# A change to a kernel

A Trainium2 kernel in Tile. Each change is traced through the code before it is run; then its result is given, and at the end why.

## The inputs

From the reference program:

~~~python
D_MODEL = 1024
BATCH = 1
SEQ = 1024
DEPTH = 2
DEC_BATCH = 8
DEC_SEQ = 16
PAST_LEN = 1024
CHUNK = 64
HEAD_DIM = 64
SB_WIDTH = D_MODEL // 2
N_SB_HEADS = SB_WIDTH // HEAD_DIM
CONV_CH = D_MODEL - SB_WIDTH
CONV_WIDTH = 31
CONV_STATE = CONV_WIDTH - 1
N_C_HEADS = D_MODEL // HEAD_DIM
C_WIDTH = N_C_HEADS * HEAD_DIM
LEFT_CHUNKS = 8
BAND_PAST = LEFT_CHUNKS * CHUNK
REL_CLIP = 128
N_REL = 2 * REL_CLIP + 1
D_FF = 4 * D_MODEL
Q_BLOCK = 128
N_AB = (DEPTH + 1) // 2
N_C = DEPTH // 2
AB_IN = 3 * SB_WIDTH + 2 * CONV_CH
C_IN = 3 * C_WIDTH
RMS_EPS = 1e-6
LN_EPS = 1e-5
kernel_name = 'hybrid_streaming_sb_conv_chunkband_step'
_drawn_inputs = setup_inputs
def setup_inputs(seed: int = 0) -> dict:
    key = jax.random.key(seed)
    ks = jax.random.split(key, 24)
    f32 = jnp.float32
    nrm = lambda k, shape, scale: jax.random.normal(k, shape, f32) * scale
    c_win = min(BAND_PAST, PAST_LEN)
    return {
        'x_prompt': nrm(ks[0], (BATCH, SEQ, D_MODEL), 1.0),
        'x_sample': nrm(ks[1], (DEC_BATCH, DEC_SEQ, D_MODEL), 1.0),
        'cache_sb_k': nrm(ks[2], (N_AB, DEC_BATCH, PAST_LEN, N_SB_HEADS, HEAD_DIM), 1.0),
        'cache_sb_v': nrm(ks[3], (N_AB, DEC_BATCH, PAST_LEN, N_SB_HEADS, HEAD_DIM), 1.0),
        'cache_conv': nrm(ks[4], (N_AB, DEC_BATCH, CONV_STATE, CONV_CH), 0.5),
        'cache_band_k': nrm(ks[5], (N_C, DEC_BATCH, c_win, N_C_HEADS, HEAD_DIM), 1.0),
        'cache_band_v': nrm(ks[6], (N_C, DEC_BATCH, c_win, N_C_HEADS, HEAD_DIM), 1.0),
        'norm_mix': 1.0 + nrm(ks[7], (DEPTH, D_MODEL), 0.02),
        'norm_ffn': 1.0 + nrm(ks[8], (DEPTH, D_MODEL), 0.02),
        'norm_final': 1.0 + nrm(ks[9], (D_MODEL,), 0.02),
        'w_in_ab': nrm(ks[10], (N_AB, D_MODEL, AB_IN), D_MODEL ** -0.5),
        'w_out_ab': nrm(ks[11], (N_AB, SB_WIDTH + CONV_CH, D_MODEL), (SB_WIDTH + CONV_CH) ** -0.5),
        'dw_w': nrm(ks[12], (N_AB, CONV_WIDTH, CONV_CH), CONV_WIDTH ** -0.5),
        'dw_b': nrm(ks[13], (N_AB, CONV_CH), 0.02),
        'conv_ln_g': 1.0 + nrm(ks[14], (N_AB, CONV_CH), 0.02),
        'conv_ln_b': nrm(ks[15], (N_AB, CONV_CH), 0.02),
        'w_in_c': nrm(ks[16], (N_C, D_MODEL, C_IN), D_MODEL ** -0.5),
        'w_out_c': nrm(ks[17], (N_C, C_WIDTH, D_MODEL), C_WIDTH ** -0.5),
        'rel_bias': nrm(ks[18], (N_C, N_C_HEADS, N_REL), 0.5),
        'w_up': nrm(ks[19], (DEPTH, D_MODEL, D_FF), D_MODEL ** -0.5),
        'w_down': nrm(ks[20], (DEPTH, D_FF, D_MODEL), D_FF ** -0.5),
    }
def setup_inputs(seed=0):
    import zlib
    import numpy as np
    out = dict(_drawn_inputs(seed))
    spreads = {}
    factors = {'norm_final': 23.077,
     'dw_b': 3.184,
     'conv_ln_g': 18.354,
     'conv_ln_b': 17.067,
     'cache_sb_k': 11.651,
     'cache_band_k': 10.507,
     'norm_ffn': 5.084,
     'rel_bias': 18.222,
     'cache_band_v': 3.116}
    for name, (base, spread) in spreads.items():
        noise = np.random.default_rng([zlib.crc32(name.encode()), seed]).standard_normal(out[name].shape)
        drawn = base * np.exp(spread * noise) if base else spread * noise
        out[name] = __import__('jax').numpy.asarray(drawn.astype(out[name].dtype))
    for name, factor in factors.items():
        out[name] = (out[name] * factor).astype(out[name].dtype)
    return out
~~~

## The kernel

This version passes the check below. Parts that the changes do not touch are left out, as marked.

~~~python
from contextlib import ExitStack
import concourse.bass as bass
import concourse.tile as tile
from concourse import mybir
from concourse.masks import make_identity
from concourse._compat import with_exitstack
F32 = mybir.dt.float32
F32R = mybir.dt.float32r
AF = mybir.ActivationFunctionType
ALU = mybir.AluOpType
PSUM = bass.MemoryType.PSUM
DRAM = bass.MemoryType.DRAM
P = 128
D = 1024
KC = 8
T = 1152
TP = 1024
TAPS = (26, 36, 38, 24)
G = 384
NG = 3
# ... lines 21 to 26 left out
UP = CW - 1 + TP
US = CW - 1 + 16
UW = UP + 8 * US
# ... lines 30 to 32 left out
NS = slice(TP, T)
# ... lines 34 to 37 left out
class Step:
    def __init__(self, pe, go, dve=0.0, name=None, after=None, lag=0.0):
        self.pe, self.go, self.dve, self.name, self.after, self.lag = pe, go, dve, name, after, lag
# ... lines 41 to 48 left out
        for n, steps in enumerate(lists):
# ... lines 50 to 82 left out
    def tile(self, shape, dtype, tag, name):
        return self.pool.tile(shape, dtype, tag=tag, name=name, bufs=self.bufs.get(tag, 1))
# ... lines 85 to 87 left out
    def tile(self, shape, dtype, tag, name):
        return self.pool.tile([P, self.n], dtype, self.tag, name)[:, :shape[1]]
@with_exitstack
def tile_trunk(ctx, tc, ins, outs):
# ... lines 92 to 97 left out
    put = nc.gpsimd.dma_start
# ... lines 99 to 104 left out
    dram = ctx.enter_context(tc.tile_pool(name="dram", bufs=1, space=DRAM))
# ... lines 106 to 114 left out
    for t, n in ((norms, "norms"), (dw, "dw"), (cvec, "cvec")):
        (nc.scalar.dma_start if n == "norms" else put)(t, ins[n])
# ... lines 117 to 120 left out
    for i in range(2):
        mv = mask1[:, i, :].rearrange("p (b t) -> p b t", t=16)
        nc.gpsimd.affine_select(mv, mv, pattern=[[-16, 4], [0, 16]], compare_op=ALU.is_ge, fill=NEG, base=0,
                                channel_multiplier=1)
        nc.gpsimd.affine_select(mv, mv, pattern=[[16, 4], [0, 16]], compare_op=ALU.is_ge, fill=NEG, base=15,
                                channel_multiplier=-1)
        if i == 0:
            nc.gpsimd.affine_select(mv, mv, pattern=[[-16, 4], [-1, 16]], compare_op=ALU.is_gt, fill=NEG, base=0,
                                    channel_multiplier=1)
    for b in range(4):
        for i in range(2):
            put(masks[32 * b + 16 * i:32 * b + 16 * i + 16, :, 64:128], mask1[16 * b:16 * b + 16])
    cat_d = [dram.tile([KC, P, T], F32, name=f"cat_d{l}") for l in range(2)]
    x_d = dram.tile([P, KC, T], F32, name="x_d")
    xm_d = [dram.tile([P, KC, T], F32, name=f"xm_d{l}") for l in range(2)]
    xr_d = [dram.tile([KC, P, T], F32, name=f"xr_d{l}") for l in range(2)]
    hb_d = [dram.tile([7, NF // 2, P, TH], F32, name=f"hb_d{l}") for l in range(2)]
    hs_d = [dram.tile([NF // 4, P, 3, 2, 2, P], F32, name=f"hs_d{l}") for l in range(2)]
    def split(hi, lo, src):
        ACT(hi, src, AF.Copy)
        return tt(lo, src, f(hi), ALU.subtract)
# ... lines 142 to 146 left out
    def load_split(src, pl, name, n=512, st=None, hl=None):
# ... lines 148 to 151 left out
        split(hl[:, 0, :n], hl[:, 1, :n], st[:, :n])
        return hl
    def load_w(src, name, ks, pl=None):
        got = {}
        for half in range(2):
            mine = [k for k in ks if k // 4 == half]
            if mine:
                lo, n = min(mine), max(mine) - min(mine) + 1
                hl = load_split(src[:, lo * P:(lo + n) * P], pl or sp, f"{name}_{half}", n * P)
                got.update({k: (hl, (k - lo) * P) for k in mine})
        return got
    def dense(ps, w, act, g, ks, per=12):
        todo = [(k, a, b) for k in ks for a, b in SPLIT]
        def some(i):
            def go():
                for n in range(i, min(i + per, len(todo))):
                    k, a, b = todo[n]
                    hl, at = w()[k]
                    mm(ps()[:, :G], hl[:, a, at:at + P], act[g][k // 4][b][:, k % 4, :], start=n == 0,
                       stop=n == len(todo) - 1)
            return go
        return [Step(min(per, len(todo) - i) * G * PASS, some(i)) for i in range(0, len(todo), per)]
    def place(c, i, dtype, name):
        return hpool.tile([P, T], dtype, tag=f"a{c}{i}", name=f"{name}_{c}{i}")
    class Part:
        def __init__(self, tiles, g, half, i, name):
            self.tiles, self.g, self.half, self.i, self.name = tiles, g, half, i, name
        def __getitem__(self, at):
# ... lines 180 to 183 left out
            return self.tiles[key][rows, self.g * G:self.g * G + G][:, cols]
# ... lines 185 to 188 left out
    def new_hs(name):
        return [[new_h(g, half, name) for half in range(2)] for g in range(NG)]
    def rstd_of(r, pl, acc, scale, eps, name, pin=lambda ins: ins, cnt=NG):
# ... lines 192 to 215 left out
    def add_square(acc, x, pl, name):
        sq = pl.tile([P, G], F32, tag="t1" if acc is not None else "acc", name=f"sq_{name}")
# ... lines 218 to 228 left out
    def chunk_steps(n, got, ahead, h, ks, evac, name, depth=1, per=12):
        steps = [Step(0.0, lambda: [ahead(n + d) for d in range(depth + 1)], 1200.0)]
        for g in range(NG):
# ... lines 232 to 237 left out
            steps.append(Step(0.0, lambda g=g, ps=ps: evac(ps(), g), 470.0))
        return steps
    def halves_steps(n, got, ahead, h, ks, evac, name):
        early, late = [Step(0.0, lambda: [ahead(n + d) for d in range(2)], 1200.0)], []
        for g in range(NG):
# ... lines 243 to 249 left out
            late += [two, Step(0.0, lambda g=g, ps=ps: evac(ps(), g), 470.0)]
        return early, late
    def chunks_steps(ns, got, ahead, h, ks, evac, name, depth=1):
        steps = [Step(0.0, lambda: [ahead(n) for n in range(ns[0], ns[-1] + depth + 1)])]
        for g in range(NG):
            for n in ns:
# ... lines 256 to 261 left out
                steps.append(Step(0.0, lambda n=n, g=g, ps=ps: evac(n, ps(), g), 470.0))
        return steps
    def expand(qs, kd, kl, q, k):
        for i in range(2):
            own = slice(64 * i, 64 * i + 64)
            oth = slice(64 - 64 * i, 128 - 64 * i)
# ... lines 268 to 273 left out
    class Cat:
        def __init__(self, layer, p, pl, direct=None):
            self.layer, self.p, self.pl, self.direct = layer, p, pl, direct
        def put(self, piece, rows, c0, n):
            if self.direct is None:
                put(cat_d[self.layer][self.p, rows, c0:c0 + n], piece[rows, :n])
                return
            at = c0
            while at < c0 + n:
                g = at // G
                m = min(c0 + n, g * G + G) - at
                hi, lo = (x[rows, self.p % 4, at - g * G:at - g * G + m] for x in self.direct[g][self.p // 4])
                split(hi, lo, piece[rows, at - c0:at - c0 + m])
                at += m
    def weigh_steps(vs, ends, wk, cat, i, t, blocks, name, scored):
# ... lines 289 to 309 left out
        def finish():
            own = slice(64 * i, 64 * i + 64)
# ... lines 312 to 315 left out
            for e in range(2):
                cols = slice(e * P, e * P + P)
                dst, rows = (piece, slice(0, 64)) if one and e == 0 else (tmp, slice(64, 128))
                ACT(dst[own, cols], av[rows, cols], AF.Identity, bias=ends()[rows, i, 2 * t + e:2 * t + e + 1])
            prior["weights"] = tt(piece[own, one:], av[0:64, one:256], tmp[own, one:], ALU.add)
            cat.put(piece, own, t * 256, 256)
# ... lines 322 to 326 left out
        def turns(gi):
            return Step(tcost(gi), lambda: turn(gi), 0.0, f"turn{name}{gi}", None if gi else scored, 4500)
# ... lines 329 to 333 left out
        return ([turns(gi) for gi in range(last + 1)]
                + [Step(sum(pcost(gi) for gi in range(last + 1)), prods, 330.0, f"out{name}", f"turn{name}{last}", lag)])
    def split_weigh_steps(vs, wk, cat, i, t, blocks, name, scored):
# ... lines 337 to 348 left out
        def turn(gi):
# ... lines 350 to 356 left out
            split(wh[:, :used], wl[:, :used], tp[:, :used])
# ... lines 358 to 367 left out
        def finish():
            own = slice(64 * i, 64 * i + 64)
# ... lines 370 to 374 left out
            cat.put(piece, own, t * 256, 256)
# ... lines 376 to 382 left out
        def turns(gi):
            return Step(tcost(gi), lambda: turn(gi), dcost(gi), f"turn{name}{gi}", None if gi else scored, 4500)
        lag = 4500 if cat.layer == 0 else 2500
        def prods(gi):
            if gi < last:
                return Step(pcost(gi), lambda: prod(gi), 0.0, None, f"turn{name}{gi}", lag)
            return Step(pcost(gi), lambda: (prod(gi), finish()), 330.0, f"out{name}", f"turn{name}{gi}", lag)
        steps = [turns(0)]
# ... lines 391 to 397 left out
    def sample_caches(layer, p, pl):
# ... lines 399 to 401 left out
        for bg in range(2):
            if layer == 0:
                for c in range(4):
                    srcs["k", bg, c] = ins["sb_k"][p, bg * 4:bg * 4 + 4, :, c * 256:(c + 1) * 256]
            else:
                srcs["k", bg, 0] = ins["band_k"][p, bg * 2:bg * 2 + 2]
        for bg in range(2):
            for c in range(4 if layer == 0 else 1):
                srcs["v", bg, c] = ins["sb_v" if layer == 0 else "band_v"][p, bg, :, c * wide:(c + 1) * wide]
# ... lines 411 to 426 left out
    def sample_steps(layer, p, bg, s, wk, load, soft, cs):
# ... lines 428 to 433 left out
        def queries():
            for i in range(2):
                own = slice(64 * i, 64 * i + 64)
                src = s["qn"][own, bg * 64:bg * 64 + 64].rearrange("p (b q) -> p b q", q=16)
                ACT(qb[own].rearrange("p (b h q) -> p b h q", h=2, q=16)[:, :, i], src, AF.Copy)
        def keys(c):
# ... lines 440 to 443 left out
            for b in range(4):
                own = slice(32 * b, 32 * b + 32)
# ... lines 446 to 465 left out
        def prod(k4):
# ... lines 467 to 469 left out
            for j in range(4):
                v = load("v", bg, (4 * k4 + j) // nv)
                for b in range(4):
                    own = slice(32 * b, 32 * b + 32)
# ... lines 474 to 484 left out
        return ([Step(100.0, queries, 0.0, f"q{name}")]
                + [Step(1300.0 * nz / nk, lambda c=c: keys(c), 0.0, None, f"q{name}", 3000) for c in range(nk)],
                [Step(215.0, new_keys, 2700.0 if layer == 0 else 1600.0, f"new{name}")],
                [Step(436.0 if k4 else 545.0, lambda k4=k4: turn(k4), 0.0, f"st{name}{k4}", f"new{name}",
                      6000 if layer == 0 else 4000) for k4 in range(nz)],
                [Step(2000.0, lambda k4=k4: prod(k4), 0.0, f"o{name}{k4}", f"st{name}{k4}", 1200) for k4 in range(nz)]
                + [Step(109.0, spread, 240.0, None, f"o{name}{nz - 1}", 1200)])
# ... lines 492 to 496 left out
    def sample_out(cat, wk, p):
        box = {}
        def cs(bg, tq):
            if bg == 0:
                box["t"] = wk.tile([P, P], F32, tag="cs", name=f"cs{cat.layer}{p}")
            for i in range(2):
                own = slice(64 * i, 64 * i + 64)
                dst = box["t"][own, bg * 64:bg * 64 + 64].rearrange("p (b q) -> p b q", q=16)
                nc.vector.tensor_copy(dst, tq[own, 0:P].rearrange("p (b h q) -> p b h q", h=2, q=16)[:, :, i])
            if bg == 1:
                cat.put(box["t"], slice(0, P), TP, P)
        return cs
    def pipeline(jobs, carry):
        steps = []
        for first, second, tail in jobs:
            h = (len(carry) + 1) // 2
            steps += [first] + carry[:h] + [second] + carry[h:]
            carry = tail
        return steps, carry
    def mixer0():
        with ExitStack() as st:
            ep = Bufs(st.enter_context(pool("early0")), sg=3, kp=2)
            cp = Bufs(st.enter_context(pool("cache0")), ct=3)
            qb = ep.tile([P, P], F32, "qb", "qb0")
            nc.gpsimd.memset(qb, 0.0)
            maskd = ep.tile([P, P], F32R, "maskd", "maskd")
            unit = ep.tile([P, P], F32R, "unit", "unit")
            rp = Bufs(st.enter_context(pool("rstd0")), rv=4)
            pp = Bufs(st.enter_context(pool("pair0")), ve=2)
            wk = Bufs(st.enter_context(pool("work0")), wt=4, wts=1, cat=2)
            S = {"qb": qb}
            order = []
            for e in (0, 1):
                order += [16 + e, 12 + e]
            for p in range(4):
                mine = [p, 4 + p, 8 + p]
                if 1 <= p < 3:
                    mine[1:1] = [16 + p + 1, 12 + p + 1]
                order += mine
            ks = range(KC)
            got, ahead = weights_ahead([(ins["w_in_ab"][n], ks) for n in order], "wi")
            at = {n: i for i, n in enumerate(order)}
# ... lines 539 to 545 stand in the diff
                if g == 0:
                    assert c < 2 or tapped[c - 2] == CW
                    us[c] = cv.tile([P, UW], F32, "u", f"u{c}")
                    nc.gpsimd.memset(us[c][:, 0:CW - 1], 0.0)
                    dma(us[c][:, UP:].rearrange("p (b t) -> p b t", t=US)[:, :, 0:CW - 1], ins["conv_in"][:, c])
                for dst, src, r in u_parts(c, ps, g):
                    if g == 2:
                        ACT(dst, src, AF.Sigmoid)
                        continue
                    tt(dst, src, r, ALU.mult)
                    ACT(dst, dst, AF.Sigmoid)
                    tt(dst, dst, r, ALU.mult)
            def u_parts(c, ps, g):
                n = G if g < 2 else TP - 2 * G
                o = CW - 1 + g * G
                parts = [(us[c][:, o:o + n], ps[:, :n], rstd[g][:, :n])]
                if g == 2:
                    parts.append((us[c][:, UP:].rearrange("p (b t) -> p b t", t=US)[:, :, CW - 1:],
                                  ps[:, n:G].rearrange("p (b t) -> p b t", t=16), None))
                return parts
            def value(c, ps, g):
                for dst, src, _ in u_parts(c, ps, g):
                    tt(dst, src, dst, ALU.mult)
                if g == 2:
                    put(outs["conv_p"][c], us[c][:, TP:UP])
                    put(outs["conv_s"][c], us[c][:, UP:].rearrange("p (b t) -> p b t", t=US)[:, :, 16:])
            def tap(c, j):
                if j == 0:
                    ys[c] = cv.tile([P, T], F32, "y", f"y{c}")
                u, y = us[c], ys[c]
                wj = dw[:, c, j:j + 1]
                pairs = ((y[:, 0:TP], u[:, j:j + TP]),
                         (y[:, TP:].rearrange("p (b t) -> p b t", t=16),
                          u[:, UP:].rearrange("p (b t) -> p b t", t=US)[:, :, j:j + 16]))
                with tc.issue_after(prior["weights"].ins) if prior else ExitStack():
                    for dst, src in pairs:
                        if j == 0:
                            nc.vector.tensor_scalar(dst, src, wj, cvec[:, 0, c:c + 1], ALU.mult, ALU.add)
# ... lines 584 to 589 stand in the diff
            taps = [Step(0.0, lambda c=c, j=j: tap(c, j), 1340.0) for c in range(4) for j in range(CW)]
            def ag(c):
                return (chunk_steps(at[16 + c], got, ahead, h, ks, lambda ps, g: gate(c, ps, g), f"g{c}")
                        + chunk_steps(at[12 + c], got, ahead, h, ks, lambda ps, g: value(c, ps, g), f"a{c}"))
            def start():
                sg, kp = (ep, "sg", TP), (ep, "kp", TP + P)
                places = (((sg, 2), (sg, 2), (sg, 2), (kp, 2)),
                          ((kp, 2), ((pp, "sq", T), 3), ((pp, "sk", T), 3)),
                          (((pp, "vs", 2048), 5), ((pp, "sv", T), 3)))
                both = wk.tile([P, TP + P], F32, "sgs", "accs")
                accs.extend([both[:, :G], both[:, G:2 * G], wk.tile([P, 512], F32, "wts", "acc2")[:, :G]])
                xs = {}
                def tokens(g, i):
                    (pl, tag, w), n = places[g][i]
                    c0 = sum(m for _, m in places[g][:i])
                    t = pl.tile([P, w], F32, tag, f"x{g}{i}")[:, :n * G].rearrange("p (c t) -> p c t", c=n)
                    dma(t, ins["x"][g, :, c0:c0 + n, :])
                    xs.update({(g, c0 + c): t[:, c, :] for c in range(n)})
                def weights(n, half):
                    src = ins["w_in_ab"][order[n]][:, half * 512:half * 512 + 512]
                    st[n, half] = (src, staging(src, f"wf{n}{half}"))
                def ready(n, half):
                    src, t = st[n, half]
                    hl = None
                    if n > 1:
                        tag = ("q0", "q1", "k0", "k1")[2 * n - 4 + half]
                        hl = ep.tile([P, TP], F32R, tag, f"hf{n}{half}").rearrange("p (a t) -> p a t", a=2)
                    hl = load_split(src, sp, f"wf{n}{half}", st=t, hl=hl)
                    got.setdefault(n, {}).update({4 * half + k: (hl, k * P) for k in range(4)})
                def halves(g, half):
                    for c in range(4 * half, 4 * half + 4):
                        n0.split(xs[g, c], c, slice(g * G, g * G + G))
                def scaled():
                    for c in range(KC):
                        x = xs[2, c]
                        stt(x, x, norms[:, 0, c:c + 1], rstd[2], ALU.mult, ALU.mult)
                        split(*(t[:, c % 4, :] for t in n0.h[2][c // 4]), x)
                def squares(g):
                    for c in range(KC):
                        n0.square(xs[g, c], c, slice(g * G, g * G + G), c == 0)
# ... lines 630 to 669 left out
                n0.rows[0]()
                for n in range(3):
                    evacs[n](ps[n, 0], 0)
                ready(3, 0)
                ready(3, 1)
                sums(1, 1)
                squares(1)
                for n in (3, 2):
                    sums(n, 3 - n)
                evacs[3](ps[3, 0], 0)
                n0.rows[1]()
                squares(2)
                for n in range(3):
                    evacs[n](ps[n, 1], 1)
                sums(3, 1)
                n0.rows[2]()
                scaled()
                evacs[3](ps[3, 1], 1)
                sums(0, 2)
                sums(1, 2)
                ahead(4)
                sums(2, 2)
                for n in range(3):
                    evacs[n](ps[n, 2], 2)
                sums(3, 2)
                evacs[3](ps[3, 2], 2)
                tri = wk.tile([P, P], F32, "wn", "tri")
                nc.gpsimd.memset(tri, 0.0)
                nc.gpsimd.affine_select(tri, tri, pattern=[[-1, P]], compare_op=ALU.is_gt, fill=NEG, base=0,
                                        channel_multiplier=1)
                nc.vector.tensor_copy(maskd, tri)
                nc.vector.tensor_copy(unit, ident)
            def proj(p):
                steps = []
                for n, tag in enumerate(("sq", "sk", "sv")):
                    def evac(ps, g, n=n, tag=tag):
                        if g == 0:
                            S[tag, p] = pp.tile([P, T], F32, tag, f"{tag}0{p}")
                        if g < 2:
# ... lines 709 to 716 stand in the diff
                q, k = S["sq", p], S["sk", p]
                expand(qs, kd, kl, q, k)
                S["qn"] = pp.tile([P, P], F32, "qn", f"qn0{p}")
                S["kn"] = pp.tile([P, P], F32, "kn", f"kn0{p}")
                ACT(S["qn"], q[:, TP:], AF.Copy, scale=0.125)
                ACT(S["kn"], k[:, TP:], AF.Copy)
            def differences(p):
                v = S["sv", p]
                ends = S["ends", p] = pp.tile([P, 2, 8], F32, "ve", f"ve{p}")
                for i in range(2):
                    for rows in (slice(0, 64), slice(64, 128)):
                        ACT(ends[rows, i], v[64 * i:64 * i + 64, P - 1:TP:P], AF.Copy)
                tt(v[:, 1:TP][:, ::-1], v[:, 0:TP - 1][:, ::-1], v[:, 1:TP][:, ::-1], ALU.subtract)
                ACT(v[:, 0:1], v[:, 0:1], AF.Copy, scale=-1.0)
            def expand_v(p, g):
                v = S["sv", p]
                if g == 0:
                    differences(p)
                tp = bank(f"vt0{p}{g}")
                for i in range(3):
                    c = (3 * g + i) * P
                    nc.tensor.transpose(tp[:, i * P:(i + 1) * P], v[:, c:c + P], ident)
                n = 3 if g < 2 else 2
                ACT(vs[:, 3 * g:3 * g + n], tp[:, :n * P].rearrange("p (j h d) -> p j h d", j=n, h=2), AF.Copy)
                if g == 2:
                    S["vn"] = pp.tile([P, P], F32, "vn", f"vn0{p}")
                    ACT(S["vn"], tp[:, 2 * P:3 * P], AF.Copy)
            def stick(keep, n):
                if n < 512:
                    nc.vector.tensor_tensor_scan(keep[:, 0:n][:, ::-1], keep[:, 0:n][:, ::-1],
                                                 ones[:, 0:1].to_broadcast([P, n]), 1.0, ALU.mult, ALU.mult)
                    return
                even, odd = keep[:, 0:n:2], keep[:, 1:n:2]
                nc.vector.tensor_tensor_scan(even[:, ::-1], odd[:, ::-1], even[:, ::-1], 1.0, ALU.mult, ALU.mult)
                tt(odd[:, :n // 2 - 1], odd[:, :n // 2 - 1], even[:, 1:], ALU.mult)
            def attend(p, cat):
                def job(i, t):
                    ws = {}
                    def one(q):
                        n = (q + 1) * P
                        keep = ep.tile([P, TP], F32, "sg", f"sg{p}{i}{q}")
                        qc = slice(q * P, q * P + P)
# ... lines 759 to 777 left out
                    return (Step(cost(q0), lambda: one(q0), dcost(q0)),
                            Step(cost(q1), lambda: one(q1), dcost(q1), f"z{name}"),
                            weigh_steps(vs, lambda: S["ends", p], wk, cat, i, t, blocks, name, f"z{name}"))
                return [job(i, t) for i in range(2) for t in range(4)]
            def soft(bg, z, zn, s):
                tt(zn[:, 0:P], zn[:, 0:P], masks[:, 0, 64 - 64 * bg:192 - 64 * bg], ALU.add)
                w = wk.tile([P, TP + P], F32, "sgs", f"sgs{s['p']}{bg}")
                keep = ep.tile([P, TP + P], F32, "kp", f"kps{s['p']}{bg}")
                for src, c, n in ((zn, TP, P), (z[1], 512, 512), (z[0], 0, 512)):
                    ACT(w[:, c:c + n], src[:, :n], AF.Sigmoid)
                    ACT(keep[:, c:c + n], src[:, :n], AF.Sigmoid, scale=-1.0)
                stick(keep, TP + P)
                tt(w[:, 0:TP + P - 1], w[:, 0:TP + P - 1], keep[:, 1:TP + P], ALU.mult)
                s["w"] = w
            start()
            qs, kd, kl = ([ep.tile([P, TP], F32R, f"{n}{i}", f"{n}{i}") for i in range(2)] for n in "qkl")
            vs = pp.tile([P, 8, 2, HD], F32, "vs", "vs0")
            run(level(proj(0), taps[:TAPS[0]]))
            taps = taps[TAPS[0]:]
            carry, cat_t = [], None
            for p in range(4):
                S["p"] = p
                expand_qk(p)
                if p < 3:
                    fill = proj(p + 1)
                    if p < 2:
                        fill[10:10] = ag(p + 2)
                    n = TAPS[p + 1]
                    mix, now, taps = [], taps[:n], taps[n:]
                else:
                    cat_t = new_hs("cat0")
                    (first, fill), now = part_out(0, range(3), pp, cat_t), []
                    for s in taps:
                        s.pe = 900.0
                    mix = taps + conv_norm(lambda: (conv_pool.close(), Bufs(st.enter_context(pool("ln")), t1=3, yl=5))[1],
                                           cat_t)
                cat = Cat(0, p, wk, cat_t)
                jobs = attend(p, cat)
                body, left = pipeline(jobs[1:], jobs[0][2])
                steps = carry + [jobs[0][0]] + [Step(327.0, lambda p=p, g=g: expand_v(p, g)) for g in range(NG)]
                if p == 3:
# ... lines 819 to 825 stand in the diff
                    steps += carry
                cs = sample_out(cat, wk, p)
                load = sample_caches(0, p, cp)
                sample = two_samples(*(sample_steps(0, p, bg, S, wk, load, soft, cs) for bg in range(2)))
                run(level(merge(steps, sample, fill, mix), now))
            return cat_t
    def conv_norm(new_pool, cat_t):
        steps = []
        pools = []
        def norm(g):
            box = {}
            def load():
                if g == 0:
                    pools.append(new_pool())
                box["y"] = [pools[0].tile([P, G], F32, "yl", f"yl{g}{c}") for c in range(4)]
                for c in range(4):
                    put(box["y"][c], cat_d[0][4 + c, :, g * G:g * G + G])
            def centre():
                yl = box["y"]
                mu = bank(f"mu{g}")
                for c in range(4):
                    mm(mu[:, :G], ones, yl[c], start=c == 0, stop=c == 3)
                for c in range(4):
                    stt(yl[c], mu[:, :G], -1.0 / 512, yl[c], ALU.mult, ALU.add)
            def squares():
                yl, box["acc"] = box["y"], None
                for c in range(4):
                    box["acc"] = add_square(box["acc"], yl[c], pools[0], f"l{g}{c}")
            def scale():
                box["r"] = pools[0].tile([P, G], F32, "r", f"rl{g}")
                diag, box["rows"], _ = rstd_of(box["r"], pools[0], box["acc"], 1.0 / 512, LN_EPS, f"l{g}")
                diag(box["acc"])
            def out(c):
                y = box["y"][c]
                tt(y, y, box["r"], ALU.mult)
                s = pools[0].tile([P, G], F32, "t1", f"ls{g}{c}")
                gg, bb = cvec[:, 1, c:c + 1], cvec[:, 2, c:c + 1]
                ACT(s, y, AF.Sigmoid, bias=bb, scale=gg)
                ACT(y, y, AF.Identity, bias=bb, scale=gg)
                tt(y, y, s, ALU.mult)
                split(cat_t[g][1][0][:, c, :], cat_t[g][1][1][:, c, :], y)
            name = f"ln{g}"
            return ([Step(50.0, load, 0.0, f"l{name}"),
                     Step(2600.0, centre, 1900.0, f"c{name}", f"l{name}", 4000), Step(500.0, squares, 1400.0),
                     Step(700.0, scale, 1200.0, f"s{name}", f"c{name}", 5000),
                     Step(800.0, lambda: box["rows"](), 0.0, None, f"s{name}", 2500)]
                    + [Step(300.0, lambda c=c: out(c), 1500.0) for c in range(4)])
        for g in range(NG):
            steps += norm(g)
        return steps
    def ready_chunks(layer, chunks, pp, cat_t):
        steps = []
        for c in chunks:
            def go(c=c):
                cr = pp.tile([P, T], F32, "sk", f"cr{layer}{c}")
                dma(cr, cat_d[layer][c])
                for g in range(NG):
                    hi, lo = (x[:, c % 4, :] for x in cat_t[g][c // 4])
                    split(hi, lo, cr[:, g * G:g * G + G])
            steps.append(Step(300.0, go))
        return steps
    def read_back(layer, c):
# ... lines 888 to 890 left out
        dma(f(tiles[c, 1]), cat_d[layer][c])
    def split_back(cs, cat_t):
        def go(c, g):
            hi, lo = (x[:, c % 4, :] for x in cat_t[g][c // 4])
            split(hi, lo, f(lo))
        return [Step(100.0, lambda c=c, g=g: go(c, g), 550.0) for g in range(NG) for c in cs]
    def part_out(layer, ks, pp, cat_t):
        wo = ins["w_out_ab"] if layer == 0 else ins["w_out_c"]
        got, ahead = weights_ahead([(wo[fc], ks) for fc in range(KC)], f"wo{layer}a")
        steps, xo = [], {}
        def old(fc):
            if fc < KC and fc not in xo:
                xo[fc] = pp.tile([P, T], F32, ("sq", "sv")[fc % 2], f"xo{layer}{fc}")
                if layer == 0:
                    dma(xo[fc].rearrange("p (g t) -> p g t", g=NG), ins["x"][:, :, fc, :].rearrange("g p t -> p g t"))
                else:
                    dma(xo[fc], x_d[:, fc, :])
        for fc in range(KC):
            def evac(ps, g, fc=fc):
                xs = xo[fc][:, g * G:g * G + G]
                tt(xs, xs, ps[:, :G], ALU.add)
                if g == 2:
                    put(xm_d[layer][:, fc, :], xo[fc])
            steps.append(Step(0.0, lambda fc=fc: (old(fc), old(fc + 1))))
            steps += chunk_steps(fc, got, ahead, cat_t, ks, evac, f"oa{layer}{fc}", per=6)
        n = -(-len(SPLIT) * len(ks) // 6) + 1
        first = [steps[i] for i in (1, 2, 2 + n, 2 + 2 * n)]
        return first, [s for s in steps if s not in first]
    def mixer1(nx, win):
        h, rstd = nx.h, nx.r
        with ExitStack() as st:
            ep = Bufs(st.enter_context(pool("early1")), s=4, bp=2)
            cp = Bufs(st.enter_context(pool("cache1")), ct=2)
            pp = Bufs(st.enter_context(pool("pair1")))
            wk = Bufs(st.enter_context(pool("work1")), ss=1, wt=4, wts=2, cat=3, tot=4, mx0=4, mx1=4)
            qb = ep.tile([P, P], F32, "qb", "qb1")
            nc.gpsimd.memset(qb, 0.0)
            qs, kd, kl = ([ep.tile([P, TP], F32R, f"{n}{i}", f"{n}{i}") for i in range(2)] for n in "qkl")
            vs = pp.tile([P, 8, 2, 2, HD], F32R, "vs", "vs1")
            S = {"qb": qb}
            got, ahead = win
            ks = range(KC)
            def staged(p, n, ps, g):
# ... lines 934 to 940 left out
                if g == 0:
                    S[tag, p] = pp.tile([P, T], F32, tag, f"{tag}1{p}")
                tt(S[tag, p][:, g * G:g * G + G], ps[:, :G], rstd[g], ALU.mult)
                if g == 2 and n:
                    put(outs["c_k" if n == 1 else "c_v"][p], S[tag, p])
            def proj(p):
                if p == 0:
                    return (chunks_steps([0, 1], got, ahead, h, ks, lambda n, ps, g: staged(0, n, ps, g), "c")
                            + [Step(0.0, lambda: expand_qk(0))]
                            + chunk_steps(2, got, ahead, h, ks, lambda ps, g: staged(0, 2, ps, g), "c02"))
                steps = []
                for n in range(3):
                    def evac(ps, g, n=n):
                        staged(p, n, ps, g)
                    if (p, n) == (7, 2):
                        early, late = halves_steps(23, got, ahead, h, ks, evac, "c72")
                        late[-1].name = "p72"
                        S["late"] = late
# ... lines 959 to 963 left out
            def expand_qk(p):
                q, k = S["sq", p], S["sk", p]
                expand(qs, kd, kl, q, k)
                S["qn"] = pp.tile([P, P], F32, "qn", f"qn1{p}")
                S["kn"] = pp.tile([P, P], F32, "kn", f"kn1{p}")
                ACT(S["qn"], q[:, TP:], AF.Copy, scale=0.125)
                ACT(S["kn"], k[:, TP:], AF.Copy)
            def expand_v(p, g):
                v = S["sv", p]
# ... lines 973 to 977 left out
                tv = tp[:, :G].rearrange("p (j h d) -> p j h d", j=3, h=2)
                dst = vs[:, 3 * g:3 * g + n]
                split(dst[:, :, :, 0, :], dst[:, :, :, 1, :], tv[:, :n])
                if g == 2:
                    S["vn"] = pp.tile([P, P], F32, "vn", f"vn1{p}")
                    ACT(S["vn"], tp[:, 2 * P:3 * P], AF.Copy)
# ... lines 984 to 993 left out
            def biases(p):
                bs = S["bs", p] = wk.tile([P, 704], F32, "bs", f"bs{p}")
# ... lines 996 to 1000 left out
            def bias_p(p, i):
                bp = ep.tile([P, 640], F32, "bp", f"bp{p}{i}")
# ... lines 1003 to 1005 left out
                S["bp", p, i] = bp
            def attend(p, cat):
                def job(i, t):
                    ws = {}
                    def one(q):
# ... lines 1011 to 1013 left out
                        s = ep.tile([P, 640], F32, "s", f"s{p}{i}{q}")
                        pieces = []
                        qc = slice(q * P, q * P + P)
                        for c, m in ((0, n),) if n <= 512 else ((0, 384), (384, 256)):
                            z = bank(f"zc{p}{i}{q}{c}")
                            kc = slice(k0 + c, k0 + c + m)
                            mm(z[:, :m], qs[i][:, qc], kd[i][:, kc], start=True, stop=False)
                            mm(z[:, :m], qs[i][:, qc], kl[i][:, kc], start=False, stop=True)
                            pieces.append((z[:, :m], S["bp", p, i][:, b0 + c:b0 + c + m], c, m))
# ... lines 1023 to 1030 left out
                    return (Step(cost(q0), lambda: one(q0), 1100.0), Step(cost(q1), lambda: one(q1), 1100.0, f"z{name}"),
# ... lines 1032 to 1040 left out
            carry, cat_t = [], None
            for p in range(8):
                S["p"] = p
                if p == 6:
                    cat_t = new_hs("cat1")
                cat = Cat(1, p, wk, cat_t if p == 7 else None)
# ... lines 1047 to 1050 left out
                turned = [Step(327.0, lambda p=p, g=g: expand_v(p, g)) for g in range(NG)]
                steps = carry + [jobs[0][0]] + turned + [jobs[0][1]] + body
                if p == 7:
                    turned[0].after, turned[0].lag, turned[-1].name = "p72", 2000.0, "v7"
                    steps = (carry + [Step(0.0, lambda: read_back(1, 6), 0.0, "back")] + [*jobs[0][:2]] + turned + body)
                carry = left
                cs = sample_out(cat, wk, p)
                sample = [Step(0.0, lambda p=p: biases(p))]
                load = sample_caches(1, p, cp)
                sample += two_samples(*(sample_steps(1, p, bg, S, wk, load, soft, cs) for bg in range(2)))
                back = []
                if p < 7:
                    fill = proj(p + 1)
                else:
                    first, rest_out = part_out(1, range(3), pp, cat_t)
                    rest_out[0].after = "v7"
                    fill = S["late"] + split_back(range(3), cat_t) + first + rest_out
                    steps += carry
                    back = ([Step(0.0, lambda: [read_back(1, c) for c in range(3, 6)], 0.0, "backs", "p72")]
                            + split_back(range(3, 6), cat_t) + split_back([6], cat_t))
# ... lines 1071 to 1074 left out
                held = fill[-2:] if p < 7 else []
                mixed = merge(steps, sample, fill[:len(fill) - len(held)], back)
# ... lines 1077 to 1079 left out
            return cat_t
# ... lines 1081 to 1083 left out
        def tile(self, shape, dtype, tag, name):
            self.n += 1
            return self.places[(self.n - 1) % len(self.places)]
    def rest(layer, ks, cat, rst, mp, then, soon=None):
        name = f"m{layer}"
        def own(tag, dtype, n=T):
# ... lines 1090 to 1092 left out
        two_raw = own("xr", F32, 2 * T)
        spare = [two_raw[:, :T], two_raw[:, T:], own("xr2", F32), own("xr3", F32)]
        few = [own(f"hl{n}", F32R, 1024) for n in range(2)]
        third = own("th", F32R)
        temps = own("tm", F32, 2 * T)
        small = own("sm", F32R, 2 * P)
        low = [own(f"lo{n}", F32R) for n in range(3)]
# ... lines 1100 to 1126 left out
        nx = Next(2 * layer + 1, rst, Turns([extra[:, g * G:g * G + G] for g in range(NG)]), name)
# ... lines 1128 to 1132 left out
        def combine(c):
            x1, x2 = x[c], x[c + 4]
            w1, w2 = (norms[:, 2 * layer + 1, k:k + 1] for k in (c, c + 4))
            one, two = slice(0, TH), slice(TH, TP)
            d, t3, t2, t4 = (temps[:, n * TH:n * TH + TH] for n in range(4))
            sd = temps[:, 4 * TH:4 * TH + P]
            def halves(key, src, w):
                hi, lo = sample_combo(key, c) if key in ("s1", "s2", "sd") else (combo(key, c)[:, i] for i in range(2))
                if w is None:
                    split(hi, lo, src)
                else:
                    ACT(hi, src, AF.Copy, scale=w)
                    stt(lo, src, w, f(hi), ALU.mult, ALU.subtract)
# ... lines 1146 to 1159 left out
        def evac(n, ps, g):
            fc = order[n]
            xs = x[fc][:, g * G:g * G + G]
            tt(xs, xs, ps[:, :G], ALU.add)
            nx.square(xs, fc, slice(g * G, g * G + G), n == 0, add=nc.gpsimd.tensor_tensor)
            if g == NG - 1:
                put(xr_d[layer][fc], x[fc])
# ... lines 1167 to 1194 left out
        def seven(i, e):
# ... lines 1196 to 1234 left out
            else:
                split(parts[0], parts[1], src)
# ... lines 1237 to 1253 left out
        def put_pair(k, u, src):
            put(hb_d[layer][k, 2 * u:2 * u + 2].rearrange("m p t -> p m t"), src.rearrange("p (m t) -> p m t", m=2))
# ... lines 1256 to 1258 left out
        def sample_rows(u):
            if u < NU - 1:
                t = own("tm", F32R, 2 * T)
# ... lines 1262 to 1267 left out
        def sample_hidden(u):
# ... lines 1269 to 1276 left out
            split(hl[:, :, 0], hl[:, :, 1], y4)
            put(hs_d[layer][u, :, 0:2].rearrange("p e m a t -> p (e m a t)"), f(both))
            tt(d, y[:, 256:512], y[:, 0:256], ALU.subtract)
            hl = diff.rearrange("p (n a t) -> p n a t", n=2, a=2)
            split(hl[:, :, 0], hl[:, :, 1], d.rearrange("p (n t) -> p n t", n=2))
            put(hs_d[layer][u, :, 2].rearrange("p m a t -> p (m a t)"), f(diff))
        def units(u):
# ... lines 1284 to 1293 left out
            def sample(k):
# ... lines 1295 to 1297 left out
                if u not in samples:
                    samples[u] = bank(f"us{name}{u}")
# ... lines 1300 to 1394 left out
        NJ = NF // 2
# ... lines 1396 to 1417 left out
        def load_b(i):
            k, n, j = todos[i]
            if not braw:
                t = own("xr", F32, 2 * T)
                braw.extend(t[:, q * TH:q * TH + TH] for q in range(4))
                places[1] = f_r(t[:, 4 * TH:])
            cols = slice(0, TH) if n is None else slice(n * TQ, n * TQ + TQ)
            bs[i] = braw[i % 4][:, :cols.stop - cols.start]
            fetch(bs[i], hb_d[layer][k, j][:, cols])
        def temp_again():
            if "t" not in again:
                again["t"] = own("tm", F32R, 2 * T)
# ... lines 1430 to 1445 left out
        def split_b(i):
# ... lines 1447 to 1454 left out
            pinned(split(t[:, 0], t[:, 1], bs[i]))
# ... lines 1456 to 1494 left out
        for i, (k, n, j) in enumerate(todos):
            hi, lo = (i - 2, i - 2) if k in (3, 5) else (i - 3, i - 2)
            before = hi - 2
            if layer == 1 and k == 5:
                lo = 5 * NJ + 2 * j if j < 8 else i - 1 - (NJ - 1 - j)
                hi, before = lo - 1, lo - 4
# ... lines 1501 to 1503 left out
            at(max(hi, -1), 2, weights_hi, i)
            at(max(i - 2, -1), 3, split_b, i)
            at(max(lo, -1), 4, weights_lo, i)
# ... lines 1507 to 1523 left out
        def products(i, m):
            k, n, j = todos[i]
            first = k in heads and j == 0
            b, (w, _) = bs[i], ws[i]
            if first and (m, n) not in banks:
                banks[m, n] = bank(f"pd{layer}{k}{m}{n}")
            ps = banks[m, n][:, :b.shape[2]]
            for s, (a, h) in enumerate(SPLIT):
                mm(ps, w[:, a, m * P:m * P + P], b[:, h], start=first and s == 0, stop=j == NJ - 1 and s == 2,
# ... lines 1533 to 1565 left out
        late = range(len(todos) - 3, len(todos))
        def item(i):
# ... lines 1568 to 1570 left out
            if i in late:
                if i < late[-1]:
                    return
                whole = then(x, *final[k], n, sq if n is None else sq_of)
                for m in range(4):
                    for l in late:
# ... lines 1577 to 1608 left out
    class Next:
# ... lines 1610 to 1614 left out
        def acc(self, at, n):
            if self.accs:
                return self.accs[at // G]
            if self.sums is None:
                self.sums = self.rst.tile([P, T], F32, "acc", f"acc{self.name}")
            return self.sums[:, at:at + n]
        def split(self, xs, c, cols):
            tiles = chunks.setdefault(self.name, {})
            for i in range(2):
                if (c, i) not in tiles:
                    tiles[c, i] = place(c, i, F32R, self.name)
            hi, lo = (tiles[c, i][:, cols] for i in range(2))
            nw = norms[:, self.which, c:c + 1]
            ACT(hi, xs, AF.Copy, scale=nw)
            stt(lo, xs, nw, f(hi), ALU.mult, ALU.subtract)
        def square(self, xs, c, cols, first, add=tt):
            n = cols.stop - cols.start
            acc = self.acc(cols.start, n)
            if first:
# ... lines 1634 to 1638 left out
        def end(self, g, at=None, n=G, diag=True, **how):
            if self.all is None:
                self.all = self.rst.tile([P, T], F32, "r", f"r{self.name}")
            at = g * G if at is None else at
# ... lines 1643 to 1652 left out
    with pool("mlp0") as mp_:
# ... lines 1654 to 1657 left out
        def then0(x, e, half, n, sq):
            n1.sq = sq
            cols = (slice(0, TH), slice(TH, TP), NS)[half]
            cs = range(4 * e, 4 * e + 4)
            def square(c):
                n1.square(x[c][:, cols], c, cols, c == (4 if half == 1 else 0))
                put(x_d[:, c, cols], x[c][:, cols])
            squares = [lambda c=c: square(c) for c in cs]
            splits = [lambda c=c: n1.split(x[c][:, cols], c, cols) for c in cs]
# ... lines 1667 to 1686 left out
    with pool("mlp1") as mp_:
# ... lines 1688 to 1690 left out
        def then1(x, e, half, n, sq):
# ... lines 1692 to 1694 left out
            cols = slice(at, at + (TH if n is None else TQ)) if half < 2 else NS
            tail = slice(TP - TQ, TP)
            def scaled(c):
                ACT(x[c][:, tail], x[c][:, tail], AF.Copy, scale=norms[:, 4, c:c + 1])
            def out(c, cols):
                xs = x[c][:, cols]
                stt(xs, xs, norms[:, 4, c:c + 1], fin.all[:, cols], ALU.mult, ALU.mult)
                put(outs["y"][c, :, cols if cols.start != TP else slice(TP - TQ, TP - TQ + P)], xs)
# ... lines 1703 to 1713 left out
            if e == 1:
                return (todo + [lambda: fin.end(0, 0, TH)] + [lambda c=c: scaled(c) for c in cs]
                        + [int, int, lambda: fin.run_rows(0)] + [lambda c=c: out(c, slice(TH)) for c in range(KC)])
# ... lines 1717 to 1719 left out
            def end():
# ... lines 1721 to 1723 left out
                for m, (j, h) in enumerate(((0, 1), (1, 1), (0, 0), (1, 0))):
# ... lines 1725 to 1731 left out
                    dma(outs["yt"][j, :, h * 512:h * 512 + 512], o)
# ... lines 1733 to 1735 left out
_OUTS = {"y": (8, 128, 896), "yt": (2, 128, 1024), "sb_k": (4, 128, 1152), "sb_v": (4, 128, 1152), "conv_p": (4, 128, 30),
         "conv_s": (4, 128, 8, 30), "c_k": (8, 128, 1152), "c_v": (8, 128, 1152)}
def _lay_out(i):
# ... lines 1739 to 1757 left out
    o["sb_k"] = a["cache_sb_k"][0].reshape(8, 1024, 4, 128).transpose(2, 0, 3, 1)
    o["sb_v"] = (a["cache_sb_v"][0].reshape(2, 4, 8, 128, 4, 128).transpose(4, 0, 3, 2, 1, 5)
# ... lines 1760 to 1773 left out
def kernel(**inputs):
# ... lines 1775 to 1782 left out
    outs = {k: nc.dram_tensor(f"out_{k}_dram", s, F32, kind="ExternalOutput").ap() for k, s in _OUTS.items()}
    with tile.TileContext(nc) as tc:
        tile_trunk(tc, ins, outs)
# ... lines 1786 to 1792 left out
    sk, sv, ck, cv = (tokens(r[k]) for k in ("sb_k", "sb_v", "c_k", "c_v"))
# ... lines 1794 to 1796 left out
    out += [ck[512:1024].reshape(1, 1, 512, 16, 64), cv[512:1024].reshape(1, 1, 512, 16, 64)]
    out += [sk[1024:].reshape(1, 8, 16, 8, 64), sv[1024:].reshape(1, 8, 16, 8, 64), conv_s]
    out += [ck[1024:].reshape(1, 8, 16, 16, 64), cv[1024:].reshape(1, 8, 16, 16, 64)]
    return tuple(out)
~~~

## The check

Each version is built for the chip and then run in the instruction-level simulator with its race detector on. The run must end, and the outputs must be finite and agree with the reference within bounds. A version can fail by a data race, a semaphore race, a deadlock, NaN or inf, wrong values, a read of memory that it has not written, or a refusal by the build. The simulator fills memory that was never written with NaN and refuses most reads of bytes that still belong to an earlier tile. Tile gives a tile its slot at its first write; tiles of one tag take their slots in the order in which the code first writes them, while other ready work may be reordered; a deadlock over slots is found when the kernel is built. The race detector takes semaphore waits and drains, with what follows from them, as order. Queue order serves between TensorE's matmuls and transposes, except in the row-tile case below; on another engine it does not order a compute instruction's write after an earlier compute instruction's read, whatever the distance. It also counts as data races, when nothing orders them, two engines on one PSUM bank and 32-partition quadrant, reads included; two matmuls from different row tiles of one tiling mode into one bank and quadrant; and two Pool instructions in which different Q7 cores both read or both write the same 16 partitions, the cores being counted from each operand's start partition. A wait on an engine's compute instruction covers its earlier compute instructions. Most reads of SBUF or PSUM bytes last written under another tensor's name are refused, padding included.

## Change 1, to the kernel above

~~~diff
--- before.py
+++ after.py
@@ -539,7 +539,7 @@
             accs = []
             n0 = Next(0, rp, Lent(wk, "wt", 512), "h0", accs)
             h, rstd = n0.h, n0.r
-            us, ys, tapped = {}, {}, [0] * 4
+            us, ys, tapped, crs = {}, {}, [0] * 4, {}
             conv_pool = ExitStack()
             cv = Bufs(conv_pool.enter_context(pool("conv")), u=2, y=1)
             def gate(c, ps, g):
@@ -584,6 +584,11 @@
                         else:
                             stt(src if j == CW - 1 else dst, src, wj, dst, ALU.mult, ALU.add)
                 tapped[c] += 1
+                if (c, j) == (3, 4):
+                    crs[0] = cv.tile([P, UW], F32, "u", "cr0")
+                    crs[1] = ep.tile([P, T], F32, "kp", "cr1")
+                    for n in (1, 0):
+                        put(crs[n][:, :T], cat_d[0][n])
                 if j == CW - 1:
                     put(cat_d[0][4 + c, :, 0:TP], pairs[0][1])
                     put(cat_d[0][4 + c, :, TP:].rearrange("p (b t) -> p b t", t=16), pairs[1][1])
@@ -709,8 +714,11 @@
                             tt(S[tag, p][:, g * G:g * G + G], ps[:, :G], rstd[g], ALU.mult)
                         else:
                             ACT(S[tag, p][:, g * G:], ps[:, :G], AF.Copy)
-                        if g == 2 and n:
-                            put(outs["sb_k" if n == 1 else "sb_v"][p], S[tag, p])
+                        if g == 2 and n == 1:
+                            put(outs["sb_k"][p], S[tag, p])
+                        if g and n == 2:
+                            own = slice(0, 2 * G) if g == 1 else slice(2 * G, T)
+                            put(outs["sb_v"][p][:, own], S[tag, p][:, own])
                     steps += chunk_steps(at[4 * n + p], got, ahead, h, ks, evac, f"p{p}{n}")
                 return steps
             def expand_qk(p):
@@ -819,7 +827,11 @@
                     late, = ready_chunks(0, [2], pp, cat_t)
                     late.name, late.after, late.lag = "ready", carry[-1].name, 3000.0
                     fill[0].after, fill[0].lag = "ready", 5000.0
-                    fill = ready_chunks(0, range(2), pp, cat_t) + first + [late] + fill
+                    fill = first + [late] + fill
+                    def come(c, g):
+                        hi, lo = (x[:, c, :] for x in cat_t[g][0])
+                        split(hi, lo, crs[c][:, g * G:g * G + G])
+                    steps = [Step(0.0, lambda c=c, g=g: come(c, g)) for g in range(NG) for c in range(2)] + steps
                 steps += [jobs[0][1]] + body
                 carry = left
                 if p == 3:
~~~

### Trace

1. The diff, hunk by hunk.
 - Hunk 1: `crs = {}` joins `us, ys, tapped`. No memory.
 - Hunk 2: in `tap`, at `(c, j) == (3, 4)`, a tile `cr0` of `[P, UW]` in `cv` tag `u` (bufs 2) and a tile `cr1` of `[P, T]` in `ep` tag `kp` (bufs 2). Two Pool-queue DMAs fill their first 1152 columns from `cat_d[0][0]` and `cat_d[0][1]`.
 - Hunk 3: the `sb_v` output goes out in two pieces, at g = 1 and g = 2, instead of one.
 - Hunk 4: `ready_chunks(0, range(2), ...)` leaves `fill`. Six `come(c, g)` steps split `crs[c]` into `cat_t[g][0]` at the head of p = 3's `steps`.

2. Shapes and space. `conv_p` is 30 wide and is `us[c][:, TP:UP]` with `UP = CW - 1 + TP`, so CW = 31, UP = 1054 and US = 46. UW = 1054 + 8·46 = 1422, and `crs[0][:, :T]` takes 1152 of those columns. `kp` tiles in `soft` are `[P, TP + P]`, also 1152 wide, so `cr1` has that size. No tag grows, and no byte is added.

3. Hunk 3. At g = 1, `own = slice(0, 768)`. `evac` has by then written 0:384 and 384:768 of `S["sv", p]` with `tt(... rstd[g] ...)`. At g = 2 it is `slice(768, 1152)`, written by the `ACT` copy just before. The union is 0:1152 with no overlap. `differences(p)` rewrites `v` in place at the next pair, after both DMAs in program order; Tile tracks write after read and emits the wait. For n = 1 the put is unchanged. Closed.

4. Slot for `cr0`. The first writes in tag `u` are u0, u1, u2, u3, then `cr0`, so `cr0` needs the slot of u2. Readers and writers of u2 are `gate`, `value` (the puts of `conv_p` and `conv_s`), the taps of c = 2, and at j = 30 the puts to `cat_d[0][6]` from `pairs`. All are issued before tap (3, 4), since `taps` runs c outer, j inner. None waits on anything issued after `cr0`. Closed.

5. Slot for `cr1`. Can two buffers of `kp` serve `cr1` and the `kps` tiles at once? `cr1` lives until the last `come(1, g)` at p = 3. Tile allocates from a free pool, so the other `kp` slot can serve `kps20` and then `kps21`, each dying inside `stick` and the multiply after it. This costs overlap; no cycle is visible.

6. When is tap (3, 4) issued? Its index is 3·31 + 4 = 97, counting from 0. `TAPS = (26, 36, 38, 24)`. Before the loop, `run(level(proj(0), taps[:TAPS[0]]))` issues 0..25. At p = 0, `n = TAPS[1]` = 36 issues 26..61. At p = 1, `n = TAPS[2]` = 38 issues 62..99. At p = 2, `n = TAPS[3]` = 24 issues 100..123. The sum is 124 = 4·31. The assertion `tapped[c - 2] == CW` for gate(3) in p = 1 agrees: taps 0..61 finish channels 0 and 1. So tap (3, 4) falls in the run of p = 1, third from the last tap.

7. Who has written `cat_d[0][0]` by then? Pair 0's seven earlier tails finish in p = 0. Its eighth, `left`, becomes `carry` and stands at the head of `steps` in p = 1. Where `level` places tap 97 against these is in left-out lines, but the tap is the 36th of 38, and the carried tail comes first in `steps`. This chunk is very probably complete.

8. Who has written `cat_d[0][1]` by then? `jobs = attend(p, cat)` returns eight jobs in the order i = 0, t = 0..3, then i = 1, t = 0..3. `pipeline(jobs[1:], jobs[0][2])` puts each tail between the next job's two halves, and returns the last job's tail as `left`. The tail is `weigh_steps`, whose last step calls `prods` and with it `finish`, whose `cat.put(piece, own, t * 256, 256)` writes DRAM. For pair 1, job (i = 1, t = 3) has its tail in `left`; `carry = left` holds it, and `steps = carry + ...` of p = 2 issues it. With `own = slice(64, 128)` and c0 = 768, that put covers `cat_d[0][1, 64:128, 768:1024]`.

9. Does any other line write those bytes earlier? `Cat(0, p, wk, cat_t)` has `cat_t` None for p < 3, so `put` goes to `cat_d[layer][p]` only, one pair each. `sample_out` covers columns 1024:1152. The conv results use `cat_d[0][4 + c]`. Nothing else printed writes row block 1 at 768:1024. The puts of p = 1 for i = 1, t = 2 cover 512:768.

10. Does Tile move the load behind the write? `run(level(...))` for p = 1 issues all of `now` before the loop reaches p = 2. The DMA `put(crs[1][:, :T], cat_d[0][1])` is therefore traced before the put of step 8. Tile's dependencies follow program order: the later put is a write after this read and waits for it. The order is fixed in the wrong direction. It is not a race, since a dependency joins the two, but the load takes 64 rows × 256 columns that nothing has written. The simulator's fill there is NaN.

11. The removed code against this. The old `ready_chunks(0, range(2))` issued `dma(cr, cat_d[layer][c])` in p = 3's `fill`, after the carry of pair 1 had run in p = 2, so its reads followed every put. The move forward loses that for chunk 1.

12. Consequence if the copy itself were let through: `come(1, 2)` splits `crs[1][:, 768:1152]` into `cat_t[2][0]`, the operand of `part_out`, and rows 64:128 would carry NaN into every output chunk of tokens 768 on.

13. Remaining places. `come` uses `cat_t[g][0]` and `x[:, c, :]` for c = 0, 1; `split` takes an SBUF F32 source and F32R destinations, legal for ScalarE and VectorE. `come` is placed at the head of `steps`, while `conv_pool.close()` sits in `mix`'s first `load` step. Whether `merge` puts all three `come(0, g)` before it is in left-out lines. `first` no longer has the two chunk steps ahead of it in `fill`; its products read `cat_t`, and their order against `come` in `merge` is also unseen. Both are possible faults, later than step 10.

14. Weighing. Steps 3 to 5 close. The order risks of step 13 are only possible and arise at p = 3. The fault of steps 6 to 10 holds on every schedule and is met in p = 1: `cr1` is loaded from `cat_d[0][1]` before pair 1's last block is put there. The forecast is a failure by reading DRAM scratch never written, with NaN as its visible form should the read not be stopped itself.

Verdict before the run: it reads memory that it has not written, or goes out of bounds (chance of passing: 4 in 100).

### Result

The version produced NaN or inf.

~~~text
NonfiniteError: cat_d0_109 has 49152 nan elements, 33.33333333333333%
~~~

## Trying a fix

Steps 8 to 10 found this. `cat_d0_109` is the read of `cat_d[0][1]` at tap (3, 4): 49152 of 128 × 1152 elements are NaN, three 64 × 256 blocks' worth, the late block of step 8 among them. The load must follow pair 1's carry, in p = 2.

~~~diff
--- before.py
+++ after.py
@@ -587,7 +587,8 @@
                 if (c, j) == (3, 4):
                     crs[0] = cv.tile([P, UW], F32, "u", "cr0")
+                    put(crs[0][:, :T], cat_d[0][0])
+                if (c, j) == (3, CW - 1):
                     crs[1] = ep.tile([P, T], F32, "kp", "cr1")
-                    for n in (1, 0):
-                        put(crs[n][:, :T], cat_d[0][n])
+                    put(crs[1][:, :T], cat_d[0][1])
                 if j == CW - 1:
                     put(cat_d[0][4 + c, :, 0:TP], pairs[0][1])
~~~

Tap (3, 30) is the last of the 24 taps in p = 2, and pair 1's carry heads that run's `steps`, so the load likely follows every put of chunk 1. Chunk 0 stays at tap 97, likely behind pair 0's carry. No byte is added, and one `kp` slot stays free for `soft`. The order of `come` against `first` and `conv_pool.close()` rests on left-out lines and is the main remaining risk. Chance of passing: 77 in 100.

The patched version passed the check.

The pass confirms that chunk 1's load at tap (3, 30) follows pair 1's last put, and that chunk 0's may stay at tap 97; the forecast guessed both orders from left-out lines. The patch cures the fault in the simulator's run (not run on a chip). It gives up 26 taps of lead for `cr1`. The split `sb_v` output passed only along with the rest, so nothing tested it alone.

## Why change 1 failed

Tile orders accesses as they are traced: a load traced before a put of the same bytes is not moved behind it; the put waits for the load. Before the change, the loads stood in p = 3's `fill`, after the run of p = 2 that issues pair 1's carried tail. The NaN fill comes from the check. A chip would be harmed too (not run): stale DRAM bytes would be split into `cat_t` and reach the outputs.

The trace in hindsight. Steps 6 and 8 decided it: tap 97 falls in p = 1, while pair 1's tail is issued in p = 2.

Step 10 is false in "the load takes 64 rows × 256 columns that nothing has written". That is 16384 elements, a third of what the message counts; the carried block is only the one that step 8 derives. The rest is either the blocks (i = 1, t = 1, 2), or the block (i = 1, t = 2) and the 128 × 128 sample columns; the message separates neither. Step 12 falls short in the same way: either reading includes columns 512:768, so `come(1, 1)` would carry NaN too, not `come(1, 2)` alone.

Step 8 is false in "puts each tail between the next job's two halves". `pipeline` places only `carry[:h]` there; `carry[h:]`, with the tail's last step and so its put, follows the second half. The put of (i = 1, t = 2) therefore comes after both halves of the last job, near the end of p = 1's `steps`, which fits its being missing at tap 97.

The verdict led with a read of unwritten memory; the check reported NaN, which step 14 named as its visible form.

Steps 7 and 13 rested on left-out `level` and `merge` lines. The patched version keeps chunk 0's load at tap 97, the `come` placement and the bare `first`, so its pass settles step 7 and both doubts of step 13 for the simulator. The slots of steps 4 and 5 are cleared of a deadlock by the failing version itself, which was built and ran as far as the NaN; the pass clears them again with `cr1` loaded later.

To carry over. When a read-back from DRAM scratch is hoisted into a software-pipelined loop, count which iteration issues it and compare with the iteration that issues the producer's carried tail; where both fall in one iteration, compare their places in the merged run as well, because Tile orders accesses only as they are traced.
